# A change to a kernel

A Trainium2 kernel in raw Bass. Each change is traced through the code before it is run; then its result is given, and at the end why.

## The inputs

From the reference program:

~~~python
D_MODEL = 2048
BATCH = 1
SEQ = 256
DEPTH = 2
MIX_WIDTH = D_MODEL
A_HEAD_DIM = 64
A_WIDTH = 3 * D_MODEL // 8
A_Q_HEADS = A_WIDTH // A_HEAD_DIM
A_KV_HEADS = A_Q_HEADS // 3
A_GROUP = A_Q_HEADS // A_KV_HEADS
A_KV_WIDTH = A_KV_HEADS * A_HEAD_DIM
WINDOW = 128
ATTN_BLOCK = 128
ROPE_THETA = 500000.0
ROT_DIM = A_HEAD_DIM // 4
B_WIDTH = D_MODEL // 4
B_CONV_WIDTH = 31
C_HEAD_DIM = 128
C_HEADS = (MIX_WIDTH - A_WIDTH - B_WIDTH) // C_HEAD_DIM
C_WIDTH = C_HEADS * C_HEAD_DIM
C_CONV_WIDTH = 4
CHUNK = 64
EPS = 1e-6
MAX_POS_OFFSET = 4096
COL_SPLITS = (A_WIDTH, A_KV_WIDTH, A_KV_WIDTH, A_WIDTH,
              2 * B_WIDTH, B_WIDTH,
              3 * C_WIDTH, C_HEADS, C_HEADS, C_WIDTH)
IN_COLS = sum(COL_SPLITS)
EXPAND = 2
D_INNER = EXPAND * D_MODEL
PLE_DIM = 256
N_MIXERS = 2
POOL_WINDOWS = (2, 4, 8, 16)
N_POOL_GROUPS = len(POOL_WINDOWS)
POOL_GROUP_DIM = D_INNER // N_POOL_GROUPS
LRU_HEADS = 16
LRU_BLOCK = D_INNER // LRU_HEADS
CONV_WIDTH = 4
def setup_inputs(seed=0):
    out = dict(first_inputs(seed))
    for name, value in second_inputs(seed + 1).items():
        if name != "x":
            out[name + "_2"] = value
    return out
def setup_inputs(seed=0):
    import zlib
    import numpy as np
    out = dict(_drawn_inputs(seed))
    spreads = {}
    factors = {'norm_w': 2.894,
     'q_norm_w': 8.0,
     'k_norm_w': 8.0,
     'sinks': 18.051,
     'b_conv_b': 5.075,
     'b_ln_w': 8.0,
     'b_ln_b': 8.0,
     'b_pw_b': 6.482,
     'c_onorm_w': 5.056,
     'conv_b_2': 26.952,
     'lru_ba_2': 194.001,
     'lru_bx_2': 64.0,
     'g_ple_in_2': 32.84,
     'g_pre_2': 6.934,
     'g_post_2': 8.0,
     'pool_b_2': 8.0,
     'pool_scale_2': 8.0,
     'lru_wa_2': 4.732,
     'g_ple_out_2': 8.0}
    for name, (base, spread) in spreads.items():
        noise = np.random.default_rng([zlib.crc32(name.encode()), seed]).standard_normal(out[name].shape)
        drawn = base * np.exp(spread * noise) if base else spread * noise
        out[name] = __import__('jax').numpy.asarray(drawn.astype(out[name].dtype))
    for name, factor in factors.items():
        out[name] = (out[name] * factor).astype(out[name].dtype)
    return out
~~~

## The kernel

This version passes the check below. Parts that the changes do not touch are left out, as marked.

~~~python
import numpy as np
import concourse.bass as bass
from concourse import mybir
from contextlib import ExitStack
F32 = mybir.dt.float32
F32R = mybir.dt.float32r
I32 = mybir.dt.int32
ALU = mybir.AluOpType
ACT = mybir.ActivationFunctionType
AX = mybir.AxisListType
T = 256
NRAW = 5
# ... lines 13 to 107 left out
    up = lambda m: ((i[:, None] // m) == (i[None, :] // m)) & ((i[:, None] % m) < m // 2) & ((i[None, :] % m) >= m // 2)
# ... lines 109 to 147 left out
        self.bank = {}
        self.final = False
    def up(self, name, *key, by=1):
        self.count[name] = self.count.get(name, 0) + by
        if not self.final:
            assert not key or (name, key) not in self.at, (name, key)
            self.at[name, key] = self.count[name]
        return self.sem[name], by
    def to(self, name, *key):
        return self.sem[name], self.at[name, key] if self.final else 1
# ... lines 158 to 168 left out
    def wait_ge(self, sem, value):
        if self.seen.get(id(sem), 0) < value:
            self.seen[id(sem)] = value
            self.e.wait_ge(sem, value)
# ... lines 173 to 190 left out
def program(nc, wall, tab, pos_d, pT_d, xin, xT_d, gpost_d, gplo_d, xsave, out):
# ... lines 192 to 197 left out
    with ctx:
        TB = ctx.enter_context(nc.sbuf_tensor("TB", [128, NT], F32))
        tb_at = nc.sbuf_base - 4 * NT
        SM = ctx.enter_context(nc.sbuf_tensor("SM", [128, 1056], F32))
# ... lines 202 to 211 left out
        Q = ctx.enter_context(nc.sbuf_tensor("Q", [128, NQ], F32))
# ... lines 213 to 215 left out
        X = over("X", 10240, [128, 2, 2048])
# ... lines 217 to 219 left out
        O = over("O", 0, [128, 2, 2048])
# ... lines 221 to 225 left out
        E = over("E", 14336, [128, 2, 2048])
        PS = ctx.enter_context(nc.psum_tensor("PS", [128, 4096], F32))
        K = Signals(nc, ctx)
        up, to = K.up, K.to
# ... lines 230 to 245 left out
        POOL_G, LRU_G = range(41, 84), range(93, 128)
        LAST_G = range(LRU_G.stop, LRU_G.stop + 8)
        def bank(g, b):
            if g in POOL_G or g in LRU_G:
                return PS[:, 2048 * (g % 2) + 512 * b:2048 * (g % 2) + 512 * b + 512]
            if g in LAST_G:
                return PS[:, 1024 * (g % 4) + 512 * b:1024 * (g % 4) + 512 * b + 512]
            return PS[:, 1024 * (g % 2) + 512 * b:1024 * (g % 2) + 512 * b + 512]
# ... lines 254 to 256 left out
        def sbank(*key):
            i = K.bank.get(key, 0)
            return PS[:, 2048 + 512 * i:2560 + 512 * i]
        ident, ones = tbl("ident"), tbl("ones")
        NH, NM = AT["ones"] + 128, AT["c_dt_bias"] + 12
        DIAG = pair(SM[:, 704:960])
        ROPE = SM[:, 64:96]
        sin_t, cos_t = (ROPE[:, 16 * k:16 * k + 16].rearrange("p (t c) -> p t c", t=2) for k in range(2))
        gs = SM[:, 128:512]
        sm = SM[:, 512:640]
# ... lines 267 to 276 left out
        CFT = sc(16950, 1024)
# ... lines 278 to 283 left out
        JUNK2 = Q[:, 20992:21504]
# ... lines 285 to 300 left out
        c8 = SM[:, 640:672]
        ng = SM[:, 672:704]
# ... lines 303 to 305 left out
        def hl_of(n, kt):
            return ("norm_v", n, "hl", kt | 1 if n in (1, 2) and kt < 12 else kt)
# ... lines 308 to 335 left out
        def sync(e, w):
            K_slot = [0]
            off = 0
            for c, (name, l, k0, nk, c0, n) in enumerate(chunks):
                if c == NP + 4:
                    e.dma_start(TB[:, NM:], tab[:, NM:]).then_inc(*up("tab", by=16))
                if c == NP:
                    e.dma_start(TB[:, NH:NM], tab[:, NH:NM]).then_inc(*up("near", by=16))
                    e.dma_start(POSI[:, 0:2], pos_d).then_inc(*up("pos", by=16))
                if c >= NRAW:
                    w.wait_ge(*to("chunk", c - NRAW))
                m = nk * n
                e.dma_start(W[:, c % NRAW, 0:m], wall[off:off + 128 * m].rearrange("(p f) -> p f", p=128)).then_inc(
                    *up(f"w{c % NRAW}", c, by=16))
                off += 128 * m
                if c == 0:
                    e.dma_start(TB[:, 0:NH], tab[:, 0:NH]).then_inc(*up("head", by=16))
                if 1 < c < NP:
                    load_x(e, c)
# ... lines 355 to 360 stand in the diff
        def tensor(e, w):
            begin, pump, finish = sides_of()
            here = {"c": 0, "g": 0, "s": 0, "up": False}
            freed = [None] * 4
            def mm(o, l, r, start=True, stop=True):
                return e.matmul(o, l, r, start=start, stop=stop, skip_group_check=True)
            def side(key, *free):
                i = here["s"] % 4
                here["s"] += 1
                for f in freed[i] or ():
                    w.wait_ge(*to(*f))
                freed[i] = free
                K.bank[key] = i
                return PS[:, 2048 + 512 * i:2560 + 512 * i]
            def released(g):
                before = (g - 3, g - 2) if g in (POOL_G[1], LRU_G[1]) else (g - 2,)
                if g in range(LAST_G.start, LAST_G.stop + 2):
                    before = ((LRU_G[-2], LRU_G[-2], LRU_G[-1], LRU_G[-1]) + tuple(LAST_G))[g - LAST_G.start:][:1]
                for ev in ("ev_a", "ev_v"):
                    for k in before:
# ... lines 381 to 386 left out
            class Group:
                def __init__(self, src, ready, ncols, mode, nk):
# ... lines 389 to 391 left out
                    self.bank = [bank(self.g, b) for b in range(ncols // 128 if mode == "wide" else 2)]
                def feed(self, kts=None, col=0, half=None, hi_first=False):
# ... lines 394 to 408 left out
                    for kl, kt in enumerate(kts):
# ... lines 410 to 420 left out
                        for n_p, (wt, s) in enumerate(passes):
# ... lines 422 to 426 left out
                            end = kl == nk - 1 and n_p == len(passes) - 1
                            if self.mode == "cm":
                                for j in range(self.ncols // 128):
                                    i = mm(self.bank[j // 2][:, 256 * (j % 2):256 * (j % 2) + 256],
                                           wt[:, kl, col + 128 * j:col + 128 * j + 128], s,
                                           start=first and j % 2 == 0, stop=last)
                            else:
                                for j in range(2):
                                    i = mm(self.bank[j][:, 0:self.ncols], s[:, 128 * j:128 * j + 128],
                                           wt[:, kl, col:col + self.ncols], start=first, stop=last)
                            if end and half is None:
                                i.then_inc(*up("chunk", c))
                            elif end:
                                i.then_inc(*up("half", *half))
                        self.done += 1
                        for _ in range(4 * (kl + 1) // nk - 4 * kl // nk):
                            pump()
                    if half is None:
                        here["c"] += 1
                def wide(self):
# ... lines 447 to 452 left out
                    for n_p, (part, wt) in enumerate(order):
# ... lines 454 to 456 left out
                        for kl in range(nk):
                            for r in self.ready(k0 + kl):
                                w.wait_ge(*to(*r))
                            x = self.src(k0 + kl)
                            s = x[:, 0] if part == "lo" else x.rearrange("p k t -> p (k t)")
                            for j in range(self.ncols // 128):
                                i = mm(self.bank[j][:, 512 - s.shape[1]:512], wt[:, kl, 128 * j:128 * j + 128], s,
                                       start=(self.done == 0 and n_p == 0 and kl == 0),
                                       stop=(self.done + nk == self.nk and n_p == 1 and kl == nk - 1))
                            if n_p == 1 and kl == nk - 1:
                                i.then_inc(*up("chunk", c))
                            if (kl + 1) % (nk // 2) == 0:
                                pump()
                    self.done += nk
                    here["c"] += 1
                def halves(self, l):
                    c = here["c"]
                    name, _, k0, nk, c0, n = chunks[c]
# ... lines 475 to 487 stand in the diff
                        pump()
                def all(self):
                    while self.done < self.nk:
                        self.feed()
            def from_h(kt):
                return H[:, kt]
            def from_y(kt):
                return YC[:, kt - 10] if 10 <= kt < 14 else H[:, kt]
            def proj(n, ncols, mode="cm"):
                Group(from_h, lambda kt: [hl_of(n, kt)], ncols, mode, 16).all()
            def turn(n, i, *ready):
                both = [side(("norm", n, k), ("norm_a", n, "xt", k + 1) if n in (1, 2) and i < 3 else
                             ("norm_v", n, "hl", k + 1)) for k in (4 * i, 4 * i + 2)]
                if n < 3 or i:
                    w.wait_ge(*to(*ready))
                for t in range(2):
                    if n >= 3 and i == 0:
                        w.wait_ge(*(to(*ready) if t else to("x_v", "first", ready[1], ready[2])))
                    for k, b in zip((4 * i, 4 * i + 2), both):
                        for j in range(2):
                            c = 128 * (k + j)
                            o = e.transpose(b[:, 256 * j + 128 * t:256 * j + 128 * t + 128], X[:, t, c:c + 128], ident)
                        if t:
                            o.then_inc(*up("norm_p", n, k))
            def first_opening():
# ... lines 513 to 515 left out
                def total():
                    yield from rest(1)
                    b = side(("norm", 0, "rb"), ("norm_a", 0, "rb"))
                    w.wait_ge(*to("norm_v", 0, "sq"))
                    for k in range(2):
                        o = mm(b[:, 0:256], ones, SQ0[:, k, :], start=(k == 0), stop=(k == 1))
                    o.then_inc(*up("norm_p", 0, "rb"))
# ... lines 523 to 527 left out
            def factors():
                w.wait_ge(*to("near"))
                w.wait_ge(*to("norm_a", 0, "rb"))
                b = side(("norm", 0, "sm"), ("norm_v", 0, "sm"))
                for t in range(2):
                    o = e.transpose(b[:, 128 * t:128 * t + 128], RBT[:, 128 * t:128 * t + 128], ident)
                o.then_inc(*up("norm_p", 0, "sm"))
            def opening(n, *steps, mode="cm"):
                def factors():
                    yield from rest(13 if n == 4 else 11)
                    b = side(("norm", n, "rb"), ("norm_v", n, "rb"))
                    w.wait_ge(*to("norm_v", n, "diag"))
                    mm(b[:, 0:256], ones, SM[:, 704:960]).then_inc(*up("norm_p", n, "rb"))
# ... lines 541 to 548 left out
            def decays(l):
                yield from rest(12)
                w.wait_ge(*to("dn_v", l, "g"))
                b = side(("dn", l, "gc"), ("dn_v", l, "gc"))
                mm(b[:, 0:12], tbl("cum"), gs[:, 12:24])
                mm(b[:, 16:28], ones, gs[:, 12:24], start=False).then_inc(*up("dn_p", l, "gc"))
                for k in range(3):
                    b = side(("dn", l, "eg", k), ("dn_v", l, "di", k), ("dn_a", l, "eg", k))
                    for j in range(4):
                        u = 4 * k + j
                        i = mm(b[:, 128 * j:128 * j + 128], gs[:, 12 + u:13 + u].to_broadcast([128, 128]),
                               tbl("cum"), start=(j == 0))
                    i.then_inc(*up("dn_p", l, "eg", k))
            def delta_net(l):
# ... lines 563 to 565 left out
                for k in range(6):
                    b = side(("dn", l, "ss", k), ("dn_a", l, "ln", k))
                    mm(b, ones, sq[:, 512 * k:512 * k + 512]).then_inc(*up("dn_p", l, "ss", k))
                yield from rest(11)
                for k in range(3):
                    b = side(("dn", l, "bt", k), ("dn_v", l, "kb", k))
                    for j in range(4):
                        u = 4 * k + j
                        i = mm(b[:, 128 * j:128 * j + 128], gs[:, u:u + 1].to_broadcast([128, 128]), ident,
# ... lines 575 to 577 left out
                for k in range(3):
                    for which, rhs_ in (("kk", KB), ("kq", CQ)):
                        b = side(("dn", l, which, k), ("dn_v", l, which, k))
                        w.wait_ge(*to("dn_v", l, "kb", 2))
                        for j in range(4):
                            us = slice(128 * (4 * k + j), 128 * (4 * k + j) + 128)
                            i = mm(b[:, 128 * j:128 * j + 128], CK[:, us], rhs_[:, us], start=(j == 0))
# ... lines 585 to 587 left out
                lo, hi = slice(0, 64), slice(64, 128)
                def blocks(k):
                    for u in range(6 * k, 6 * k + 6):
                        for r, rows in enumerate((lo, hi)):
                            at = slice(64 * (u % 6), 64 * (u % 6) + 64)
                            near, wide = slice(64 * u, 64 * u + 64), slice(128 * u + 64 * r, 128 * u + 64 * r + 64)
                            yield rows, at, near, wide, u % 6 == 0
                def by_head(r, u):
                    c = 384 * r + 64 * (u // 2)
                    return (lo, hi)[u % 2], slice(c, c + 64)
                for k in range(2):
                    b = side(("dn", l, "tu", k), ("dn_a", l, "tu", k))
                    w.wait_ge(*to("dn_v", l, "uu", 1 + k))
                    for rows, at, near, wide, first in blocks(k):
                        i = mm(b[rows, at], UU[rows, wide], ident[rows, rows], start=first)
                    i.then_inc(*up("dn_p", l, "tu", k))
                yield
                w.wait_ge(*to("dn_a", l, "cs", 3))
                w.wait_ge(*to("dn_a", l, "cs", 4))
                for src, which in ((CV, "tv"), (CK, "tk")):
                    for k in range(3):
                        b = side(("dn", l, which, k), ("dn_v", l, which, k))
                        for j in range(4):
                            us = slice(128 * (4 * k + j), 128 * (4 * k + j) + 128)
                            i = e.transpose(b[:, 128 * j:128 * j + 128], src[:, us], ident)
# ... lines 613 to 736 left out
                for k in range(3):
                    b = side(("dn", l, "on", k), ("dn_a", l, "on", k))
                    mm(b, ones, DI[:, 512 * k:512 * k + 512]).then_inc(*up("dn_p", l, "on", k))
            def conformer(l):
# ... lines 741 to 743 left out
                mm(b[:, 0:256], ones, CFT[:, 0:256]).then_inc(*up("cf_p", l, "mu"))
# ... lines 745 to 894 left out
            def lru_layer():
                def gates(n):
# ... lines 897 to 904 left out
                    for k0 in (0, 4):
                        for kl in range(2):
                            for h in range(2):
                                uh, ul = UH[:, 2 * h + kl, :], UL[h][:, kl, :]
                                for n_p, (wt, s) in enumerate(((lo, uh), (hi, ul), (hi, uh))):
                                    for j in range(2):
                                        i = mm(bank(g, k0 // 2 + h)[:, 256 * j:256 * j + 256],
                                               wt[:, k0 + 2 * h + kl, 128 * j:128 * j + 128], s,
                                               start=(kl == 0 and n_p == 0 and j == 0), stop=(kl == 1 and n_p == 2))
                        if k0 == 0:
                            i.then_inc(*up("half", "gate", n))
                        else:
                            i.then_inc(*up("chunk", c))
# ... lines 918 to 921 left out
                for i in range(2):
                    turn(4, i, "x_v", "end", 0, i)
                opening(4, *((i, "x_v", "end", 0, i) for i in (2, 3)))
# ... lines 925 to 932 left out
                        out_part(1, 2)
                proj(4, 512, "wide")
                out_part(1, 3, halves=2)
            def post(l, n):
                for i in range(4):
                    g = Group(lambda kt: (PTH[:, kt], PTL[:, kt]), lambda kt: [("d_v", "pT", l)], 512, "tm", 2)
                    g.feed(kts=range(2), col=512 * (i % 2), half=None if i == 1 or i == 3 else (l, i))
                    if i:
                        turn(n, i - 1, "x_v", "mid", l, i - 1)
                opening(n, (3, "x_v", "mid", l, 3), mode="tm")
                for i in range(2):
                    proj(n, 512, "tm")
                g = Group(from_h, lambda kt: [hl_of(n, kt)], 512, "tm", 16)
# ... lines 946 to 951 stand in the diff
            block1(0)
            block1(1)
            pool_layer()
# ... lines 955 to 960 stand in the diff
            past = []
            def act(o, a, f, *sig, lag=0, **k):
                if len(past) > lag:
                    w.wait_ge(*past[-1 - lag])
                sig = sig or ("step_a",)
                e.activation(o, a, f, **k).then_inc(*up(*sig))
                past.append((K.sem[sig[0]], K.count[sig[0]]))
            def lnexp():
                e.preload_act_table_set(LNEXP)
            def high(c):
                if c >= NCH or c not in split_no:
                    return
                s, m = split_no[c], chunks[c][3] * chunks[c][5]
                w.wait_ge(*to(f"w{c % NRAW}", c))
                if s >= NSPL:
                    w.wait_ge(*to("chunk", split_at[s - NSPL]))
                e.activation(WH[:, s % NSPL, 0:m], W[:, c % NRAW, 0:m], ACT.Copy).then_inc(*up("hi", c))
# ... lines 978 to 983 left out
            def group(n):
# ... lines 985 to 987 left out
                w.wait_ge(*to("chunk", here["c"] - 1))
                return here["g"] - 1
            def sumsq(sid, i, scratch, v, ready):
                if i == 0 and sid > 1:
                    w.wait_ge(*to("norm_v", "sum", sid - 1))
# ... lines 993 to 995 left out
                for t in range(2):
                    act(scratch, v[:, t, 512 * i:512 * i + 512], ACT.Square, "norm_a", "ss", sid, i, t,
                        accum_out=SM[:, 4 * t + i:4 * t + i + 1])
            def rstd(sid, o):
                w.wait_ge(*to("norm_v", "sum", sid))
                act(o, SM[:, 8:10], ACT.Ln, scale=1.0 / 2048, bias=tb("eps"))
                act(o, o, ACT.Exp, "norm_a", "rstd", sid, scale=-0.5, bias=0.0)
            def first_sums(dst, g, *ready):
                for r in ready:
                    w.wait_ge(*to(*r))
                for b in range(2):
                    act(dst(b), sums(g, b, 0), ACT.Copy, *(("ev_a", g) if b else ()), lag=b)
# ... lines 1008 to 1014 left out
            def turned(n, k, dst, *name):
                w.wait_ge(*to("norm_p", n, k))
                for j in range(2):
                    act(dst[:, k + j, :], sbank("norm", n, k)[:, 256 * j:256 * j + 256], ACT.Copy,
                        "norm_a", n, *name, k + j, scale=TB[:, gain[n] + k + j:gain[n] + k + j + 1], lag=j)
            def upper(n, i):
                if n:
                    w.wait_ge(*to("chunk", H_END[n]))
                for k in (4 * i, 4 * i + 2):
                    turned(n, k, HH, "hh")
            def entry(n):
                def upper_of(k, after):
                    w.wait_ge(*to("chunk", free_h[n, after]))
                    act(HH[:, k:k + 2, :], XT[:, k:k + 2, :], ACT.Copy, "norm_a", n, "hh", k + 1)
                g16 = 20 * n - 4
                yield from rest(4)
                for i in range(2):
# ... lines 1032 to 1034 left out
                    sumsq(n, i, SQX, X, ("ev_v", g16 + i))
# ... lines 1036 to 1044 left out
                sumsq(n, 2, SQX, X, ("ev_v", g16 + 2))
# ... lines 1046 to 1052 left out
            def gate(v, g, *sig):
                yield
                w.wait_ge(*to("ev_v", g))
                act(v, v, ACT.Silu, *sig)
                yield
            def taps(l, i, n, g):
# ... lines 1059 to 1062 left out
                for m in range(4 * i, 4 * i + n):
                    wk = AT["c_conv_w"] + 72 * l + 54 + m
                    act(CT[:, m, :], RAW[:, m, 3:259], ACT.Copy,
                        *(("dn_a", l, "ct", i) if m == 4 * i + n - 1 else ()), scale=TB[:, wk:wk + 1], lag=m - 4 * i)
                yield from rest(3 * n + 6)
                w.wait_ge(*to("dn_v", l, "tap", i))
                act(CT[:, 4 * i:4 * i + n, :], CT[:, 4 * i:4 * i + n, :], ACT.Silu, "dn_a", l, "cs", i)
            def decays(l, g4):
                w.wait_ge(*to("ev_v", g4))
                act(gs[:, 84:96], gs[:, 120:132], ACT.Tanh, "dn_a", l, "th", scale=0.5, bias=0.0)
                act(gs[:, 24:30], row("c_a_log", l), ACT.Exp, "dn_a", l, "ea", scale=1.0, bias=0.0)
                w.wait_ge(*to("dn_v", l, "adt"))
                act(gs[:, 144:156], gs[:, 132:144], ACT.Abs)
                act(gs[:, 144:156], gs[:, 144:156], ACT.Exp, "dn_a", l, "e", scale=-1.0, bias=0.0)
                yield from rest(12)
                w.wait_ge(*to("dn_v", l, "gc"))
                act(gs[:, 60:72], gs[:, 36:48], ACT.Exp, "dn_a", l, "bw", scale=1.0, bias=0.0)
                w.wait_ge(*to("dn_v", l, "kdw"))
                act(gs[:, 72:84], gs[:, 72:84], ACT.Exp, "dn_a", l, "kdw", scale=1.0, bias=0.0)
                for k in range(3):
                    cs = slice(512 * k, 512 * k + 512)
# ... lines 1084 to 1087 left out
            def delta_net(l):
# ... lines 1089 to 1093 left out
                for k in range(6):
                    w.wait_ge(*to("dn_p", l, "ss", k))
                    act(rn[:, 512 * k:512 * k + 512], sbank("dn", l, "ss", k), ACT.Ln, "dn_a", l, "ln", k,
                        scale=1.0, bias=tb("eps"), lag=min(k, 3))
# ... lines 1098 to 1146 left out
                for k in range(3):
                    w.wait_ge(*to("dn_p", l, "on", k))
                    act(KD[:, 512 * k:512 * k + 512], sbank("dn", l, "on", k), ACT.Ln, "dn_a", l, "on", k,
                        scale=1.0 / 128, bias=tb("eps"), lag=k)
                act(KD, KD, ACT.Exp, "dn_a", l, "onr", scale=-0.5, bias=0.0)
            def conformer(l, g):
# ... lines 1153 to 1157 left out
                for m in range(4):
                    wk = TB[:, AT["b_conv_w"] + 124 * l + 120 + m:AT["b_conv_w"] + 124 * l + 121 + m]
                    act(ACC[:, m, :], HB[:, m, 30:286], ACT.Identity, *(("cf_a", l, "acc") if m == 3 else ()),
                        scale=wk, bias=tb("b_conv_b", 4 * l + m), lag=m)
# ... lines 1162 to 1171 left out
                for m in range(4):
                    act(ACC[:, m, :], ACC[:, m, :], ACT.Silu, *(("cf_a", l, "silu") if m == 3 else ()),
                        scale=tb("b_ln_w", 4 * l + m), bias=tb("b_ln_b", 4 * l + m), lag=m)
                yield
            def attention(l):
# ... lines 1177 to 1192 left out
                def scores(q):
                    hs = slice(4 * q, 4 * q + 4)
                    w.wait_ge(*to("at_v", l, "mx", q))
                    for h in range(4 * q, 4 * q + 4):
                        for b_, (c0, c1) in enumerate(((0, 128), (128, 384))):
                            k = 12 * b_ + h
                            act(p3[:, h, c0:c1], s3[:, h, c0:c1], ACT.Exp, bias=sm[:, 56 + k:57 + k], scale=1.0,
                                accum_out=sm[:, 80 + k:81 + k], lag=min(2 * (h - 4 * q) + b_, 3))
# ... lines 1201 to 1223 left out
                e.dma_start(X[:, :, :], xs_d if l else xv_d).then_inc(*up("back", l, by=16))
                yield
            xs_d, xv_d = (v.rearrange("(t p) c -> p t c", t=2) for v in (xsave, xin))
            def block1(l):
                if l:
# ... lines 1229 to 1233 left out
                    e.dma_start(xs_d, X[:, :, :]).then_inc(*up("saved", l, by=16))
                else:
                    for i in range(NP):
# ... lines 1237 to 1244 left out
                        for k in ks:
                            act(HH[:, k, :], X0[:, k, :], ACT.Copy, "norm_a", 0, "hh", k,
                                scale=TB[:, gain[0] + k:gain[0] + k + 1])
# ... lines 1248 to 1250 left out
                    w.wait_ge(*to("norm_p", 0, "rb"))
# ... lines 1252 to 1257 left out
                if not l:
                    w.wait_ge(*to("norm_v", "rope"))
                    act(ROPE, ROPE, ACT.Sin, "norm_a", "rope")
                if not l:
                    w.wait_ge(*to("norm_v", 0, "sm"))
                g = group(4)
                w.wait_ge(*to("ev_v", g))
                for t in range(2):
                    act(AV[:, 256 * t:256 * t + 256], bank(g, t)[:, 0:256], ACT.Copy, *(("ev_a", g) if t else ()),
                        scale=SM[:, 10 + t:11 + t], lag=t)
# ... lines 1268 to 1278 left out
                for i in range(2):
                    g = group(4)
                    for t in range(2):
                        act(qv[:, t, 512 * i:512 * i + 512], bank(g, t), ACT.Copy, *(("ev_a", g) if t else ()),
                            scale=SM[:, 10 + t:11 + t], lag=t)
# ... lines 1284 to 1330 left out
            def load_gain(l, i):
                cs = slice(512 * i, 512 * i + 512)
                e.dma_start(GP[:, cs], gpost_d[l:l + 1, cs].to_broadcast([128, 512])).then_inc(
# ... lines 1334 to 1336 left out
            def pool_layer():
                def windows(g, i):
# ... lines 1339 to 1341 left out
                    if g:
                        w.wait_ge(*to("chunk", mix_end[g - 1]))
# ... lines 1344 to 1365 left out
                for g in range(4):
# ... lines 1367 to 1377 left out
                    for i in range(2):
# ... lines 1379 to 1382 left out
                        if g:
                            w.wait_ge(*to("chunk", oend))
# ... lines 1385 to 1390 left out
            def lru_layer():
                def evict_gates(n, gi):
                    if n > 1:
                        w.wait_ge(*to("y_v", "lru", n - 2, 0))
                    for k, (dst, bias) in enumerate(((LRU[n % 2][0], "lru_ba_2"), (LRU[n % 2][1], "lru_bx_2"))):
                        if k:
                            w.wait_ge(*to("chunk", gate_chunk[n]))
                        else:
                            w.wait_ge(*to("half", "gate", n))
                        for j in range(4):
                            act(dst[:, 256 * j:256 * j + 256],
                                bank(gi, 2 * k + j // 2)[:, 256 * (j % 2):256 * (j % 2) + 256], ACT.Sigmoid,
                                *((("ev_a", gi) if k else ("u_a", "r", n)) if j == 3 else ()),
                                bias=tb(bias, 4 * n + j), scale=1.0, lag=min(4 * k + j, 3))
                def chain(n):
# ... lines 1406 to 1424 left out
                    for k in range(parts):
                        j0 = 4 * (n % 2) + m * k
                        w.wait_ge(*to("z_v", n, k))
                        if n > 1 and k == 0 and n // 2 > 0:
                            w.wait_ge(*to("chunk", o_end[n // 2 - 1]))
                        act(YH[:, j0:j0 + m, :], ZT[:, j0:j0 + m, :], ACT.Copy, "y_a", "lru", n, k)
# ... lines 1431 to 1435 left out
                for i in range(2):
                    sumsq(6, i, JUNK, X, ("x_v", "end", 0, i))
                tick()
                upper(4, 3)
                for i in (2, 3):
                    sumsq(6, i, JUNK, X, ("x_v", "end", 0, i))
                rstd(6, SM[:, 10:12])
                w.wait_ge(*to("step_v", "ng"))
                e_ = SM[:, 960:992]
                act(e_, ng, ACT.Abs)
                act(e_, e_, ACT.Exp, "step_a", "c8", scale=-1.0, bias=0.0)
                gate_chunk, o_end = {}, {}
                wo = AT["conv_w_2"] + 96
                def first_tap(n, gi):
                    yield from rest(6)
                    w.wait_ge(*to("ev_v", gi))
                    if n > 1:
                        w.wait_ge(*to("chunk", gate_chunk[n - 2]))
                        w.wait_ge(*to("step_v", "ig", n - 2))
                    for m in range(4):
                        i = 4 * n + m
                        act(ucs[n % 2][:, m, :], RAWL[:, m, 3:259], ACT.Identity,
                            *(("u_a", "uc", n) if m == 3 else ()), scale=TB[:, wo + i:wo + i + 1],
                            bias=tb("conv_b_2", i), lag=m)
                    yield from rest(45 if n in (3, 5) else 15)
                    w.wait_ge(*to("uc_v", n))
                    if n:
                        w.wait_ge(*to("chunk", gate_chunk[n - 1]))
                    act(UH[:, :, :], ucs[n % 2], ACT.Copy, "u_a", "uh", n)
# ... lines 1465 to 1503 left out
            def post(l, n):
                rstd(3 + 4 * l, SM[:, 12:14])
                for i in range(4):
# ... lines 1507 to 1509 left out
                    if i in (0, 2):
                        w.wait_ge(*to("half", l, i))
                    else:
                        w.wait_ge(*to("chunk", here["c"] - 1))
                    if i == 0:
                        w.wait_ge(*(to("y_v", "pool", 3, 1) if l == 0 else to("y_v", "lru", 7, 1)))
                    for t in range(2):
                        act(E[:, t, 512 * i:512 * i + 512], bank(gi, t), ACT.Copy, *(("ev_a", gi) if t else ()),
# ... lines 1518 to 1525 left out
                for k in range(2):
                    tick()
                    for i in (2 * k, 2 * k + 1):
                        sumsq(4 + 4 * l, i, JUNK, X, ("x_v", "mid", l, i))
                rstd(4 + 4 * l, SM[:, 10:12])
                def sigmoid(i, t, gi):
                    cs = slice(512 * i, 512 * i + 512)
                    act(O[:, t, cs], bank(gi, t), ACT.Sigmoid, *(("ev_a", gi) if t else ("post_a", "sg", l, i)),
                        scale=SM[:, 10 + t:11 + t], bias=0.0)
                def square(i, t):
                    w.wait_ge(*to("post_v", "m", l, i, t))
                    act(JUNK, E[:, t, 512 * i:512 * i + 512], ACT.Square, "norm_a", "ss", 5 + 4 * l, i, t,
                        accum_out=SM[:, 4 * t + i:4 * t + i + 1])
                for i in range(3):
                    gi = group(4 if i else 2)
                    for t in range(2):
                        sigmoid(i, t, gi)
                    if i == 0:
                        w.wait_ge(*to("norm_v", "sum", 4 + 4 * l))
                    for t in range(2):
                        square(i, t)
# ... lines 1547 to 1556 stand in the diff
            block1(0)
            block1(1)
            pool_layer()
# ... lines 1560 to 1565 stand in the diff
            past = []
            def before(lag=0):
                if len(past) > lag:
                    w.wait_ge(*past[-1 - lag])
            def after(sig):
                sig = sig or ("step_v",)
                s = up(*sig)
                past.append((s[0], K.count[sig[0]]))
                return s
            def tt(o, a, b, op, *sig, lag=0):
                before(lag)
                e.tensor_tensor(o, a, b, op).then_inc(*after(sig))
            def stt(o, a, s, b, op0, op1, *sig, lag=0):
                before(lag)
                e.scalar_tensor_tensor(out=o, in0=a, scalar=s, in1=b, op0=op0, op1=op1).then_inc(*after(sig))
            def ts(o, a, s1, s2, op0, op1, *sig, lag=0):
                before(lag)
                if s2 is None:
                    e.tensor_scalar(o, a, s1, None, op0).then_inc(*after(sig))
                else:
                    e.tensor_scalar(o, a, s1, s2, op0, op1).then_inc(*after(sig))
            def copy(o, a, *sig, lag=0):
                before(lag)
                e.tensor_copy(o, a).then_inc(*after(sig))
            def reduce(o, a, op, *sig, lag=0):
                before(lag)
                e.tensor_reduce(o, a, AX.X, op).then_inc(*after(sig))
            def recip(o, a, *sig):
                before()
                e.reciprocal(o, a).then_inc(*after(sig))
            def zero(o, *sig):
                before()
                e.memset(o, 0.0).then_inc(*after(sig))
# ... lines 1599 to 1611 left out
            def group(n):
# ... lines 1613 to 1615 left out
                w.wait_ge(*to("chunk", here["c"] - 1))
                return here["g"] - 1
            def group_ahead(n):
                for _ in range(n - 1):
                    tick()
                w.wait_ge(*to("chunk", here["c"]))
# ... lines 1622 to 1626 left out
            def total(sid):
# ... lines 1628 to 1630 left out
                reduce(SM[:, 8:10], SM[:, 0:8].rearrange("p (t g) -> p t g", t=2), ALU.add, "norm_v", "sum", sid)
            gain = {0: AT["norm_w"], 1: AT["norm_w"] + 16, 2: AT["g_pre_2"], 3: AT["g_ple_in_2"],
                    4: AT["g_pre_2"] + 16, 5: AT["g_ple_in_2"] + 16}
            def lower(n, i):
                for k in range(4 * i, 4 * i + 4):
                    w.wait_ge(*to("norm_a", n, "hh", k | 1))
                    stt(HL[:, k, :], sbank("norm", n, k - k % 2)[:, 256 * (k % 2):256 * (k % 2) + 256],
                        TB[:, gain[n] + k:gain[n] + k + 1], HH[:, k, :].bitcast(F32), ALU.mult, ALU.subtract,
                        "norm_v", n, "hl", k, lag=k % 4)
            def lower_x(i):
                for j, k in enumerate(piece(i)):
                    w.wait_ge(*to("norm_a", 0, "hh", k))
                    stt(HL[:, k, :], X0[:, k, :], TB[:, gain[0] + k:gain[0] + k + 1], HH[:, k, :].bitcast(F32),
                        ALU.mult, ALU.subtract, "norm_v", 0, "hl", k, lag=j)
# ... lines 1645 to 1647 left out
            def entry(n):
                def lower_of(k):
                    w.wait_ge(*to("norm_a", n, "hh", k + 1))
                    tt(HL[:, k:k + 2, :], XT[:, k:k + 2, :], HH[:, k:k + 2, :].bitcast(F32), ALU.subtract,
                       "norm_v", n, "hl", k + 1)
# ... lines 1653 to 1665 left out
            def first_opening():
# ... lines 1667 to 1674 left out
                tt(pairs, pairs, SQ0[:, 2:4, :], ALU.add, "norm_v", 0, "sq")
# ... lines 1676 to 1679 left out
                w.wait_ge(*to("chunk", here["c"] - 1))
                return here["g"] - 1
            def opening(n, sid):
# ... lines 1683 to 1695 left out
                w.wait_ge(*to("norm_p", n, "rb"))
# ... lines 1697 to 1699 left out
                w.wait_ge(*to("chunk", here["c"] - 1))
# ... lines 1701 to 1704 left out
            def summed(dst, g):
                w.wait_ge(*to("ev_a", g))
# ... lines 1707 to 1748 left out
            def taps(l, i, n):
# ... lines 1750 to 1752 left out
                for k in range(3):
                    for m in range(n):
                        wk = TB[:, wo + 18 * k + 4 * i + m:wo + 18 * k + 4 * i + m + 1]
                        end = ("dn_v", l, "tap", i) if k == 2 and m == n - 1 else ()
# ... lines 1757 to 1783 left out
            def delta_net(l):
# ... lines 1785 to 1796 left out
                for k in range(3):
                    cs = slice(512 * k, 512 * k + 512)
# ... lines 1799 to 1801 left out
                for k in range(3):
                    cs = slice(512 * k, 512 * k + 512)
# ... lines 1804 to 1817 left out
                for k in range(3):
                    cs = slice(512 * k, 512 * k + 512)
# ... lines 1820 to 1823 left out
                for k in range(3):
                    cs = slice(512 * k, 512 * k + 512)
# ... lines 1826 to 1868 left out
            def conformer(l):
# ... lines 1870 to 1884 left out
                half = CFT[:, 0:512]
# ... lines 1886 to 1989 left out
            def block1(l):
# ... lines 1991 to 1999 left out
                if not l:
                    w.wait_ge(*to("norm_p", 0, "sm"))
# ... lines 2002 to 2059 left out
            def out_part(l, g, halves=1):
                for hf in range(halves):
                    if halves == 2 and hf:
                        finish(here["last"])
                    for i in range(4):
# ... lines 2065 to 2069 left out
                        cs = slice(512 * i, 512 * i + 512)
# ... lines 2071 to 2082 left out
            def pool_layer():
# ... lines 2084 to 2123 left out
                for g in range(4):
# ... lines 2125 to 2132 left out
                    for i in range(2):
                        gi = group(2)
                        finish(here["z"])
                        for j in range(4):
                            n = 4 * i + j
                            w.wait_ge(*to("ev_a", gi))
# ... lines 2139 to 2148 left out
            def lru_layer():
                wo = AT["conv_w_2"]
                def conv(n):
# ... lines 2152 to 2154 left out
                    for k in range(3):
                        yield from rest((4, 3, 5)[k])
                        for m in range(4):
                            i = 4 * n + m
                            wk = TB[:, wo + 32 * k + i:wo + 32 * k + i + 1]
                            stt(ucv[:, m, :], RAWL[:, m, k:k + 256], wk, ucv[:, m, :], ALU.mult, ALU.add,
# ... lines 2161 to 2166 left out
                def chain(n, gi):
# ... lines 2168 to 2170 left out
                    cut = [slice(256 * m * k, 256 * m * (k + 1)) for k in range(parts)]
                    UC = UCS[n % 2]
                    v3 = lambda ap: ap.rearrange("p (i c) -> p i c", i=m)
                    w.wait_ge(*to("ev_a", gi))
                    tt(IG, IG, UC, ALU.mult, "step_v", "ig", n, lag=1)
                    yield from rest(5 if n < 7 else 4)
                    for k, c_ in enumerate(cut):
                        w.wait_ge(*to("step_a", "sq", n, k))
                        stt(TA[:, c_], SQ2[:, c_], 1.0, TA[:, c_], ALU.add, ALU.mult)
                        ts(TA[:, c_], TA[:, c_], 0.0, None, ALU.max, None, "step_v", "ta", n, k)
                    yield from rest(16 if n == 6 else 12 if n == 7 else 5)
                    j0 = 4 * (n % 2)
                    for k, c_ in enumerate(cut):
                        w.wait_ge(*to("step_a", "rt", n, k))
                        tt(IG[:, c_], IG[:, c_], TA[:, c_], ALU.mult)
                        for j in range(m * k, m * (k + 1)):
                            js = slice(256 * j, 256 * j + 256)
                            before(j - m * k)
                            e.tensor_tensor_scan(TA[:, js], R[:, js], IG[:, js], 0.0, ALU.mult, ALU.add).then_inc(
                                *after(()))
# ... lines 2191 to 2196 left out
                    for k in range(parts):
                        js = slice(j0 + m * k, j0 + m * (k + 1))
# ... lines 2199 to 2201 left out
                def decay_rates():
                    yield from rest(23)
                    yield from softplus(c8, ng, SM[:, 960:1056], 32, "step_a", "c8")
                    ts(ng, c8, 8.0, None, ALU.mult, None)
                    ts(c8, c8, -8.0, None, ALU.mult, None, "step_v", "c8")
                ts(ng, TB[:, AT["lru_L_2"]:AT["lru_L_2"] + 32], -1.0, None, ALU.mult, None, "step_v", "ng")
# ... lines 2208 to 2234 left out
            def post(l, n):
                w.wait_ge(*to("norm_a", "rstd", 3 + 4 * l))
                for i in range(4):
                    cs = slice(512 * i, 512 * i + 512)
                    for t in range(2):
                        stt(X[:, t, cs], O[:, t, cs], SM[:, 12 + t:13 + t], X[:, t, cs], ALU.mult, ALU.add,
                            *(("x_v", "mid", l, i) if t else ("x_v", "first", "mid", l) if i == 0 else ()),
# ... lines 2242 to 2257 left out
                def gated(i, t, g):
                    v = E[:, t, 512 * i:512 * i + 512]
                    w.wait_ge(*(to("ev_a", g) if t else to("post_a", "sg", l, i)))
                    tt(v, v, O[:, t, 512 * i:512 * i + 512], ALU.mult, "post_v", "m", l, i, t, lag=t)
                def squared(i, t):
                    v = E[:, t, 512 * i:512 * i + 512]
                    before()
                    e.scalar_tensor_tensor(out=JUNK2, in0=v, scalar=1.0, in1=v, op0=ALU.mult, op1=ALU.mult,
                                           accum_out=SM[:, 4 * t + i:4 * t + i + 1]).then_inc(*after(()))
                def gained(i, t):
                    v = E[:, t, 512 * i:512 * i + 512]
                    if i < 3:
                        w.wait_ge(*to("norm_a", "ss", 5 + 4 * l, i, t))
                    tt(v, v, GL[:, 512 * i:512 * i + 512], ALU.mult, lag=t)
                for i in range(3):
                    g = group(4 if i else 2)
                    for t in range(2):
                        gated(i, t, g)
                    for t in range(2):
                        gained(i, t)
# ... lines 2278 to 2293 stand in the diff
                            lag=1 if i == 3 and t else min(2 * i + t, 3))
                    if l == 0 and i in (1, 2):
                        lower(4, i - 1)
            zero(RBT[:, :], "warm")
            for i in range(NSPL - 1):
                low(i)
                lower_x(i)
            block1(0)
            block1(1)
            pool_layer()
            post(0, 3)
            lru_layer()
# ... lines 2306 to 2365 left out
~~~

## The check

Each version is built for the chip and then run in the instruction-level simulator with its race detector on. The run must end, and the outputs must be finite and agree with the reference within bounds. A version can fail by a data race, a semaphore race, a deadlock, NaN or inf, wrong values, a read of memory that it has not written, or a refusal by the build. The simulator fills memory that was never written with NaN and refuses most reads of bytes that still belong to an earlier tile.

## Change 1, to the kernel above

~~~diff
--- before.py
+++ after.py
@@ -355,6 +355,8 @@
             ov = out.rearrange("(t p) c -> p t c", t=2)
             for g in range(4):
                 w.wait_ge(*to("x_v", "end", 1, g))
+                if g < 3:
+                    w.wait_ge(*to("post_a", "x", g))
                 e.dma_start(ov[:, :, 512 * g:512 * g + 512], X[:, :, 512 * g:512 * g + 512]).then_inc(
                     *up("out", g, by=16))
             w.wait_ge(*to("out", 3))
@@ -475,13 +477,14 @@
                     hi, lo = (v[:, i, 0:nk * n].rearrange("p (k n) -> p k n", k=nk)
                               for v, i in ((WH, split_no[c] % NSPL), (WL, c % NRAW)))
                     w.wait_ge(*to("lo", c))
-                    for j in range(2):
+                    for j, cs, sig in ((0, slice(0, 512), ("half", "t0", l)), (1, slice(0, 256), ("half", "t1", l)),
+                                       (1, slice(256, 512), ("chunk", c))):
                         for kl in range(nk):
                             x = self.src(k0 + kl)
                             for n_p, (wt, s) in enumerate(((lo, x[:, 0]), (hi, x[:, 1]), (hi, x[:, 0]))):
-                                i = mm(self.bank[j][:, 0:n], s[:, 128 * j:128 * j + 128], wt[:, kl], start=False,
+                                i = mm(self.bank[j][:, cs], s[:, 128 * j:128 * j + 128], wt[:, kl, cs], start=False,
                                        stop=(kl == nk - 1 and n_p == 2))
-                        i.then_inc(*(up("chunk", c) if j else up("half", "t0", l)))
+                        i.then_inc(*up(*sig))
                     self.done += nk
                     here["c"] += 1
                     for _ in range(4):
@@ -946,6 +949,15 @@
                 for _ in range(3):
                     g.feed()
                 g.halves(l)
+            def last_sums():
+                b = [side(("end", i), ("post_a", "x", i)) for i in range(3)]
+                for i in range(3):
+                    w.wait_ge(*to("x_v", "mid", 1, i))
+                    mm(b[i], ident, X[:, 1, 512 * i:512 * i + 512], stop=False)
+                w.wait_ge(*to("norm_v", "end", "diag"))
+                for i in range(3):
+                    mm(b[i], DIAG[:, 1, :], E[:, 1, 512 * i:512 * i + 512], start=False).then_inc(
+                        *up("norm_p", "end", i))
             w.wait_ge(*to("warm"))
             for i in range(WARM):
                 mm(PS[:, 3968:4096], RBT[:, 0:128], RBT[:, 128:256])
@@ -955,6 +967,7 @@
             post(0, 3)
             lru_layer()
             post(1, 5)
+            last_sums()
         def scalar(e, w):
             begin, pump, finish = sides_of()
             here = {"c": 0, "g": 0}
@@ -1547,10 +1560,16 @@
                 gi = skip(4)
                 w.wait_ge(*to("half", "t0", l))
                 sigmoid(3, 0, gi)
-                w.wait_ge(*to("chunk", here["c"] - 1))
-                sigmoid(3, 1, gi)
+                for h in range(2):
+                    w.wait_ge(*(to("chunk", here["c"] - 1) if h else to("half", "t1", l)))
+                    act(O[:, 1, 1536 + 256 * h:1792 + 256 * h], bank(gi, 1)[:, 256 * h:256 * h + 256], ACT.Sigmoid,
+                        *(("ev_a", gi) if h else ("post_a", "sg", l, 4)), scale=SM[:, 11:12], bias=0.0)
                 lnexp()
                 rstd(5 + 4 * l, SM[:, 12:14])
+            def last_sums():
+                for i in range(3):
+                    w.wait_ge(*to("norm_p", "end", i))
+                    act(X[:, 1, 512 * i:512 * i + 512], sbank("end", i), ACT.Copy, "post_a", "x", i)
             for i in range(2):
                 load_x(e, i)
             lnexp()
@@ -1560,6 +1579,7 @@
             post(0, 3)
             lru_layer()
             post(1, 5)
+            last_sums()
         def vector(e, w):
             begin, pump, finish = sides_of()
             here = {"c": 0, "g": 0}
@@ -2278,16 +2298,31 @@
                 for _ in range(4):
                     tick()
                 here["g"] += 1
-                for t in range(2):
-                    gated(3, t, here["g"] - 1)
-                    squared(3, t)
+                gated(3, 0, here["g"] - 1)
+                squared(3, 0)
+                for h in range(2):
+                    v = E[:, 1, 1536 + 256 * h:1792 + 256 * h]
+                    w.wait_ge(*(to("ev_a", here["g"] - 1) if h else to("post_a", "sg", l, 4)))
+                    tt(v, v, O[:, 1, 1536 + 256 * h:1792 + 256 * h], ALU.mult)
+                    before()
+                    e.scalar_tensor_tensor(out=JUNK2[:, 256 * h:256 * h + 256], in0=v, scalar=1.0, in1=v, op0=ALU.mult,
+                                           op1=ALU.mult, accum_out=SM[:, 14:15] if h else SM[:, 7:8]).then_inc(
+                                               *after(()))
+                tt(SM[:, 7:8], SM[:, 7:8], SM[:, 14:15], ALU.add)
+                before()
                 total(5 + 4 * l)
                 gained(3, 0)
                 w.wait_ge(*to("norm_a", "rstd", 5 + 4 * l))
+                if l:
+                    ts(DIAG[:, 1, :], ident, SM[:, 13:14], None, ALU.mult, None, "norm_v", "end", "diag")
                 for i in range(4):
                     cs = slice(512 * i, 512 * i + 512)
                     if i == 3:
                         gained(3, 1)
+                    if l and i < 3:
+                        stt(X[:, 0, cs], E[:, 0, cs], SM[:, 12:13], X[:, 0, cs], ALU.mult, ALU.add,
+                            "x_v", "end", l, i, lag=min(i, 2))
+                        continue
                     for t in range(2):
                         stt(X[:, t, cs], E[:, t, cs], SM[:, 12 + t:13 + t], X[:, t, cs], ALU.mult, ALU.add,
                             *(("x_v", "end", l, i) if t else ("x_v", "first", "end", l) if i == 0 else ()),
~~~

### Trace

1. Hunks in order.
- sync: each output DMA g<3 also waits on ("post_a","x",g).
- tensor `halves`: token half j=1 splits into columns 0:256 (signals ("half","t1",l)) and 256:512 (signals ("chunk",c)). Both write `self.bank[1]`.
- tensor `last_sums`: three side banks, an `ident` matmul of X[:,1,..], then a `DIAG[:,1,:]` matmul of E[:,1,..]; signals ("norm_p","end",i).
- call of `last_sums()` on tensor.
- scalar `post`: `sigmoid(3,1,gi)` splits into two 256-column reads of `bank(gi,1)`; signals ("post_a","sg",l,4) and ("ev_a",gi).
- scalar `last_sums`: copies `sbank("end",i)` into X[:,1,..]; signals ("post_a","x",i); plus its call.
- vector `post`: gated/squared for (3,1) split in halves, accumulators SM[:,7:8] and SM[:,14:15], an add, a write of DIAG[:,1,:], and for l=1, i<3 only t=0 is updated.

2. TensorE order in `halves`, with nk k-tiles and 3 passes each.
- Trip 1: `bank[0][:, 0:512]`, 3·nk matmuls, the last increments "half" key t0.
- Trip 2: `bank[1][:, 0:256]`, 3·nk matmuls, the last increments "half" key t1.
- Trip 3: `bank[1][:, 256:512]`, 3·nk matmuls, the last increments "chunk" c.
No wait stands between trip 2 and trip 3. The only wait in the function is `w.wait_ge(*to("lo", c))` ahead of the loop. Shapes: `wt[:, kl, cs]` is [128,256], the output [128,256], and `start=False` adds onto sums from the earlier `feed` calls. The group has 512 columns, so `slice(0, 512)` equals the former `0:n`. The arithmetic is unchanged.

3. Which bank is `bank[1]`? `self.bank = [bank(self.g, b) ...]`. Every branch of `bank` returns a 512-column slice at an offset that is a multiple of 512 fp32 values, for example `PS[:, 1024 * (g % 2) + 512 * b : ... + 512]`. That is 2 KiB, one whole PSUM bank, over all 128 partitions. For even g on the default branch, b=1 is columns 512:1024; trip 2 writes 512:768 and trip 3 writes 768:1024 of the same bank.

4. ScalarE reads in the new loop.
- Before the loop: wait ("half","t0",l), then `sigmoid(3, 0, gi)` reads bank 0 of the group while TensorE works in bank 1. These are different banks, so no conflict.
- h=0: wait `to("half", "t1", l)`, then `act` waits for the previous activation (`past[-1]`, lag 0) and reads `bank(gi, 1)[:, 0:256]`.
- h=1: wait `to("chunk", here["c"] - 1)`, reads columns 256:512 after all matmuls of the chunk.

Is the h=0 read kept apart from trip 3? It is released when trip 2 completes, which is the moment trip 3 starts. ScalarE does not wait for "chunk" before h=0, and TensorE does not wait for ("post_a","sg",l,4) before trip 3. So a ScalarE read of columns 0:256 and TensorE writes to columns 256:512 of one bank, on all four quadrants, have no order between them. The Trainium skill, "PSUM — Partial Sum Buffer", states that two engines on the same bank and quadrant collide even at disjoint columns, that the run ends with a collision error and wrong reads, and that PSUM must be guarded by bank, not by address. This is a bank conflict.

5. When is it met? `g.halves(l)` is in `post`, called as `post(0, 3)` and `post(1, 5)`. The split has no `if l` guard on either engine, so it arises first in `post(0, 3)`. The missing order holds on every schedule; whether the accesses overlap in time does not alter that. In the old code both tokens' reads waited for the end of writes to their bank: t=1 waited on "chunk".

6. Semaphores of the split. "half" gains one increment per layer, from TensorE matmuls only; keys t0 and t1 are distinct and counts come from `self.at`. The Trainium skill, "TensorE: Matmul & The Clock Gate", states that matmuls complete in program order, so each value names one matmul. ("post_a","sg",l,4) does not clash with keys i=0..3. "post_a" is incremented by ScalarE activations that each wait on the previous one. No ambiguous wait appears.

7. VectorE halves. h=0 waits ("post_a","sg",l,4) and reads O[:,1,1536:1792]; h=1 waits ("ev_a",g) and reads O[:,1,1792:2048]. Each `tt` has lag 0, and `before()` precedes the squared op. JUNK2 has 512 columns, halves 0:256 and 256:512 fit. SM[:,7:8] is slot 4·1+3=7 as before. SM[:,14:15] lies past rstd's SM[:,12:14] and no printed line uses it; it is written at h=1 before the add reads it, ordered by the lag-0 wait in `tt`. The `before()` ahead of `total` orders the reduce after the add.

8. DIAG write. `DIAG = pair(SM[:, 704:960])`, earlier read by `mm(b[:, 0:256], ones, SM[:, 704:960])` in `opening(4)`. That matmul precedes the final chunk on TensorE; VectorE has waited ("ev_a",g), which follows ScalarE's wait on that chunk. The overwrite is therefore ordered. The scalar SM[:,13:14] is covered by `to("norm_a", "rstd", 5 + 4 * l)`.

9. TensorE `last_sums`. Matmul one reads X[:,1] after ("x_v","mid",1,i); nothing else writes X[:,1,0:1536] later except ScalarE's copy, which waits ("norm_p","end",i). Matmul two reads E[:,1,0:1536], written by `gained(i, 1)` for i<3; the diag `ts` has lag 0 on `gained(3, 0)`, and earlier lag-0 waits cover those writes. lhsT is diagonal, so the result is X + rstd·E per token, the same as the removed `stt`. Each bank gets start=True first, then an accumulate. Operands are fp32 [128,128] by [128,512]; the definition of `pair` is left out, so DIAG's dtype is not shown.

10. Side banks against LAST_G. Side banks are PS columns 2048 to 4096. LAST_G is range(128,136), with banks at 1024·(g%4), so g=135 has g%4=3, columns 3072:4096, which are side banks 2 and 3. If the last group of `post(1,5)` is 135, three consecutive values of s%4 include bank 2 or 3. The `ident` matmuls wait only on `freed[i]` and ("x_v","mid",1,i), long since met, so with start=True they could overwrite a bank that ScalarE has yet to read for the last sigmoid. But `released` spans `LAST_G.stop + 2`, and `post` has 4 plus an opening group plus 2 plus 1 groups; the exact group number and the value of `here["s"]` depend on lines left out. This is a possible second race, later than step 4.

11. ScalarE copy and output DMA. The copy reads bank i after ("norm_p","end",i) while TensorE writes bank i+1, a different bank. ScalarE's earlier reads of X by `sumsq` are behind the lag-0 chain. DMA g<3 waits for t=0 through ("x_v","end",1,g) and for t=1 through ("post_a","x",g); g=3 keeps both tokens on VectorE. No wait cycle: diag needs rstd 9, which ScalarE issues before its `last_sums`. The removed key ("x_v","first","end",1) would be used only by a `turn` with ready "end", 1, and none is printed. The lag `min(i, 2)` calls touch disjoint column ranges.

12. Weighing. The build shows no printed cause for refusal, and the waits form no cycle. The first fault met is step 4: in `post(0, 3)` ScalarE reads columns 0:256 of `bank(gi, 1)` unordered against TensorE's writes to columns 256:512 of that bank. It exists on every schedule. The possible overwrite in step 10 comes later and is of the same kind. The forecast is a data race by PSUM bank conflict; a pass would need a detector that tracks PSUM by address only and side banks that avoid the last group.

Verdict before the run: it fails with a data race (chance of passing: 12 in 100).

### Result

The version failed with a data race.

~~~text
PsumBankConflict: PSUM bank conflict (core 0): Activation READ(PS) and the earlier PE WRITE(PS) both use PSUM bank 3, partitions 0-31, and nothing orders them: the earlier instruction is PE instruction #10574 and engine Activation is only synchronized with PE instructions through #10562.
Prior Instruction I-12252 :  PE Matmult out=[dt.float32@PS_set+1792:[[4096, 128], [1, 256]]] in=[dt.float32r@WH_set+7936:[[8192, 128], [1, 256]], dt.float32r@H_set+7808:[[8192, 128], [1, 128]]] start_tensor_calc=False stop_tensor_calc=True tile_size=(128, 128) tile_position=(0, 0)  update:S[s_chunk]++1
Current Instruction I-22169 : ACT Activation wait:S[s_post_a]>=4 out=[dt.float32@O_54_set+3584:[[4096, 128], [1, 256]]] in=[dt.float32@PS_set+1536:[[4096, 128], [1, 256]], 0, dt.float32@SM_set+11:[[1056, 128], [1, 1]], 0] func=ActivationFunctionType.Sigmoid  update:S[s_post_a]++1
~~~

## Trying a fix

Step 4 found it. The message's PE Matmult writes columns 1792:2048, trip 3; the Activation reads 1536:1792, both bank 3. Its `post_a>=4` places it at `post(0, 3)`, h=0. The read must wait on "chunk"; the halved sigmoid can stay.

~~~diff
--- before.py
+++ after.py
@@ -1562,5 +1562,5 @@
                 sigmoid(3, 0, gi)
                 for h in range(2):
-                    w.wait_ge(*(to("chunk", here["c"] - 1) if h else to("half", "t1", l)))
+                    w.wait_ge(*to("chunk", here["c"] - 1))
                     act(O[:, 1, 1536 + 256 * h:1792 + 256 * h], bank(gi, 1)[:, 256 * h:256 * h + 256], ACT.Sigmoid,
                         *(("ev_a", gi) if h else ("post_a", "sg", l, 4)), scale=SM[:, 11:12], bias=0.0)
~~~

The "chunk" increment sits on trip 3's last matmul, so both half reads now follow every write to their bank. The unread "half" value is harmless, as TensorE alone raises that count. The open risk is `last_sums`: if `post(1, 5)` ended in group 135, its side banks would clash. LAST_G's eight groups more likely match `out_part(1, 3, halves=2)`, leaving that post in columns 0:2048. A pass is likely. Chance of passing: 80 in 100.

The patched version passed the check.

The run confirms that ordering both half reads behind "chunk" clears the conflict; the patched version was not run on a chip. The patch cures the fault and adds no more order than the bank rule needs. It gives up the early read of columns 0:256 during trip 3, so the `t1` increment has no waiter left. The forecast's placing of LAST_G guessed at left-out lines, and the pass does not prove it.

## Why change 1 failed

The deciding rule comes from the Trainium skill, "PSUM — Partial Sum Buffer": two engines on one bank and quadrant collide even at disjoint columns, so the guard goes by bank. Before the change, `w.wait_ge(*to("chunk", here["c"] - 1))` ahead of `sigmoid(3, 1, gi)` protected this bank. On a chip, an overlap in time raises a collision error and colliding reads mostly return wrong data (not run here).

The trace in hindsight. Step 4 decided it.

Step 8 rests on left-out lines for where the matmul of `opening(4)` is issued; nothing in the runs speaks against it. The message's bank 3 is columns 1536:2048, which is b=1 for odd g on the default branch that step 3 quotes. Step 5's first layer is confirmed by the message: 4 is the count of "post_a" after `sigmoid(i, 0, gi)` for i = 0 to 3 in `post(0, 3)`; in `post(1, 5)` it would be at least 9.

Step 10 rested on left-out lines. The patched version leaves `last_sums` as it was and passed, so the check found no such race; this settles nothing about the chip. Step 9's DIAG dtype, also left out, was accepted by the build.

To carry over. When a matmul group's output is split by columns so that a reader can start early, compute the 512-column fp32 bank of each piece. A ScalarE or VectorE read must be ordered against every TensorE write to that bank and quadrant, not only to its own columns: either the read waits for the write, as here, or TensorE waits for the read before it writes there again.
